# Final output tail: transposes, evacuation copies and stores split into three parts shared by PE, ACT, DVE and SP

A Trainium2 kernel in raw Bass, reviewed for correctness before it was run.

## The reference

~~~python
import jax, jax.numpy as jnp
from jax import lax
import numpy as np
D_MODEL = 1024
BATCH = 1
SEQ = 512
DEPTH = 4
CHUNK = 64
N_MIXERS = 3
CONV_A_WIDTH = 31
CONV_C_WIDTH = 3
SGU_BLOCK = 128
SGU_HEADS = 8
SGU_WIDTH = 2 * D_MODEL
SGU_GROUP = SGU_WIDTH // SGU_HEADS
D_FF = -(-8 * D_MODEL // (3 * 256)) * 256
D_PLE = 256
ALPHA = (2 * DEPTH) ** 0.25
BETA = (8 * DEPTH) ** -0.25
LN_EPS = 1e-5
N_A = (DEPTH + 2) // 3
N_B = (DEPTH + 1) // 3
N_C = DEPTH // 3
kernel_name = "interleaved_conv_sgu_shortconv_deepnorm_trunk"
def layer_norm(x, g, b):
    xf = x.astype(jnp.float32)
    mu = jnp.mean(xf, axis=-1, keepdims=True)
    xc = xf - mu
    var = jnp.mean(xc * xc, axis=-1, keepdims=True)
    y = xc * lax.rsqrt(var + LN_EPS) * g.astype(jnp.float32) + b.astype(jnp.float32)
    return y.astype(x.dtype)
def rms_norm(x, g):
    xf = x.astype(jnp.float32)
    y = xf * lax.rsqrt(jnp.mean(xf * xf, axis=-1, keepdims=True) + LN_EPS) * g.astype(jnp.float32)
    return y.astype(x.dtype)
def causal_depthwise_conv(x, w):
    k, c = w.shape
    return lax.conv_general_dilated(
        x, w[:, None, :].astype(x.dtype), window_strides=(1,), padding=[(k - 1, 0)],
        dimension_numbers=("NWC", "WIO", "NWC"), feature_group_count=c)
def mixer_conformer_conv(x, w_pw1, b_pw1, w_dw, b_dw, ln_g, ln_b, w_pw2):
    h = x @ w_pw1 + b_pw1
    a, g = jnp.split(h, 2, axis=-1)
    h = a * jax.nn.sigmoid(g)
    h = causal_depthwise_conv(h, w_dw) + b_dw
    h = jax.nn.silu(layer_norm(h, ln_g, ln_b))
    return h @ w_pw2
def mixer_sgu(x, w_in, b_in, ln_g, ln_b, w_s, b_s, w_out):
    bsz, seq, _ = x.shape
    z = jax.nn.gelu(x @ w_in + b_in)
    u, v = jnp.split(z, 2, axis=-1)
    v = layer_norm(v, ln_g, ln_b)
    v = v.reshape(bsz, seq // SGU_BLOCK, SGU_BLOCK, SGU_HEADS, SGU_GROUP)
    pos = jnp.arange(SGU_BLOCK) // CHUNK
    mask = pos[:, None] >= pos[None, :]
    w_m = jnp.where(mask[None], w_s, jnp.zeros_like(w_s))
    f = jnp.einsum("hts,bnshg->bnthg", w_m, v) + jnp.transpose(b_s)[None, None, :, :, None]
    return (u * f.reshape(bsz, seq, SGU_WIDTH)) @ w_out
def mixer_short_conv(x, w_in, w_conv, w_out):
    bg, cg, h = jnp.split(x @ w_in, 3, axis=-1)
    y = causal_depthwise_conv(cg * h, w_conv)
    return (bg * y) @ w_out
def swiglu(x, w_gate, w_up, w_down):
    return (jax.nn.silu(x @ w_gate) * (x @ w_up)) @ w_down
def setup_inputs(seed: int = 0) -> dict:
    key = jax.random.key(seed)
    ks = jax.random.split(key, 32)
    f32 = jnp.float32
    def nrm(k, shape, scale):
        return jax.random.normal(k, shape, f32) * scale
    D, E = D_MODEL, SGU_WIDTH
    return {
        "x": nrm(ks[0], (BATCH, SEQ, D), 1.0),
        "p": nrm(ks[1], (DEPTH, BATCH, SEQ, D_PLE), 1.0),
        "a_w_pw1": nrm(ks[2], (N_A, D, 2 * D), D ** -0.5),
        "a_b_pw1": nrm(ks[3], (N_A, 2 * D), 0.02),
        "a_w_dw": nrm(ks[4], (N_A, CONV_A_WIDTH, D), CONV_A_WIDTH ** -0.5),
        "a_b_dw": nrm(ks[5], (N_A, D), 0.02),
        "a_ln_g": 1.0 + nrm(ks[6], (N_A, D), 0.02),
        "a_ln_b": nrm(ks[7], (N_A, D), 0.02),
        "a_w_pw2": nrm(ks[8], (N_A, D, D), BETA * D ** -0.5),
        "b_w_in": nrm(ks[9], (N_B, D, 2 * E), D ** -0.5),
        "b_b_in": nrm(ks[10], (N_B, 2 * E), 0.02),
        "b_ln_g": 1.0 + nrm(ks[11], (N_B, E), 0.02),
        "b_ln_b": nrm(ks[12], (N_B, E), 0.02),
        "b_w_s": nrm(ks[13], (N_B, SGU_HEADS, SGU_BLOCK, SGU_BLOCK), SGU_BLOCK ** -0.5),
        "b_b_s": 1.0 + nrm(ks[14], (N_B, SGU_HEADS, SGU_BLOCK), 0.02),
        "b_w_out": nrm(ks[15], (N_B, E, D), BETA * E ** -0.5),
        "c_w_in": nrm(ks[16], (N_C, D, 3 * D), D ** -0.5),
        "c_w_conv": nrm(ks[17], (N_C, CONV_C_WIDTH, D), CONV_C_WIDTH ** -0.5),
        "c_w_out": nrm(ks[18], (N_C, D, D), BETA * D ** -0.5),
        "ln1_g": 1.0 + nrm(ks[19], (DEPTH, D), 0.02),
        "ln1_b": nrm(ks[20], (DEPTH, D), 0.02),
        "ln2_g": 1.0 + nrm(ks[21], (DEPTH, D), 0.02),
        "ln2_b": nrm(ks[22], (DEPTH, D), 0.02),
        "ffn_w_gate": nrm(ks[23], (DEPTH, D, D_FF), D ** -0.5),
        "ffn_w_up": nrm(ks[24], (DEPTH, D, D_FF), D ** -0.5),
        "ffn_w_down": nrm(ks[25], (DEPTH, D_FF, D), BETA * D_FF ** -0.5),
        "ple_w_gate": nrm(ks[26], (DEPTH, D, D), D ** -0.5),
        "ple_w_proj": nrm(ks[27], (DEPTH, D_PLE, D), D_PLE ** -0.5),
        "ple_norm_g": 1.0 + nrm(ks[28], (DEPTH, D), 0.02),
    }
def reference(x, p,
              a_w_pw1, a_b_pw1, a_w_dw, a_b_dw, a_ln_g, a_ln_b, a_w_pw2,
              b_w_in, b_b_in, b_ln_g, b_ln_b, b_w_s, b_b_s, b_w_out,
              c_w_in, c_w_conv, c_w_out,
              ln1_g, ln1_b, ln2_g, ln2_b,
              ffn_w_gate, ffn_w_up, ffn_w_down,
              ple_w_gate, ple_w_proj, ple_norm_g):
    for i in range(DEPTH):
        m, j = i % N_MIXERS, i // N_MIXERS
        if m == 0:
            h = mixer_conformer_conv(x, a_w_pw1[j], a_b_pw1[j], a_w_dw[j], a_b_dw[j],
                                     a_ln_g[j], a_ln_b[j], a_w_pw2[j])
        elif m == 1:
            h = mixer_sgu(x, b_w_in[j], b_b_in[j], b_ln_g[j], b_ln_b[j],
                          b_w_s[j], b_b_s[j], b_w_out[j])
        else:
            h = mixer_short_conv(x, c_w_in[j], c_w_conv[j], c_w_out[j])
        x = layer_norm(ALPHA * x + h, ln1_g[i], ln1_b[i])
        x = layer_norm(ALPHA * x + swiglu(x, ffn_w_gate[i], ffn_w_up[i], ffn_w_down[i]),
                       ln2_g[i], ln2_b[i])
        gate = jax.nn.sigmoid(x @ ple_w_gate[i])
        x = x + gate * rms_norm(p[i] @ ple_w_proj[i], ple_norm_g[i])
    return x
_drawn_inputs = setup_inputs
def setup_inputs(seed=0):
    import zlib
    import numpy as np
    out = dict(_drawn_inputs(seed))
    spreads = {}
    factors = {'a_b_pw1': 8.0,
     'a_b_dw': 8.0,
     'a_ln_g': 54.896,
     'a_ln_b': 55.532,
     'b_b_in': 8.0,
     'b_ln_g': 64.0,
     'b_ln_b': 64.0,
     'b_b_s': 64.0,
     'ple_norm_g': 3.228,
     'ln1_g': 3.374,
     'ln1_b': 3.429,
     'ln2_g': 3.327,
     'ln2_b': 3.459}
    for name, (base, spread) in spreads.items():
        noise = np.random.default_rng([zlib.crc32(name.encode()), seed]).standard_normal(out[name].shape)
        drawn = base * np.exp(spread * noise) if base else spread * noise
        out[name] = __import__('jax').numpy.asarray(drawn.astype(out[name].dtype))
    for name, factor in factors.items():
        out[name] = (out[name] * factor).astype(out[name].dtype)
    return out
~~~

## The kernel before

This version passed the check below.

Parts that the change does not touch are left out, as marked.

~~~python
from contextlib import ExitStack
import concourse.bass as bass
from concourse import mybir
ALU = mybir.AluOpType
ACT = mybir.ActivationFunctionType
F32 = mybir.dt.float32
F32R = mybir.dt.float32r
P = 128
BANK = 512
D_MODEL = 1024
SEQ = 512
DEPTH = 4
CHUNK = 64
X_COLS = 256
TAPS_A = 31
TAPS_C = 3
TAPS_PE = 27
TAP_PARTS = ((0, 14), (14, TAPS_PE))
TAPS_LAST = 10
DIAGS_A_UNIT = 3
SGU_BLOCK = 128
SGU_HEADS = 8
SGU_WIDTH = 2 * D_MODEL
D_FF = 2816
D_PLE = 256
ALPHA = (2 * DEPTH) ** 0.25
EPS = 1e-5
DT = D_MODEL // P
FT = D_FF // P
ET = SGU_WIDTH // P
TT = SEQ // P
PAD = TAPS_A - 1
UK = 2
RING = 6
TILES = 4
LEAD = 4
HALF = SEQ // 2
SKEW = 4
AHEAD = RING - SKEW
# ... lines 40 to 126 left out
ROWS = [("ln1_g", DEPTH), ("ln1_b", DEPTH), ("ln2_g", DEPTH), ("ln2_b", DEPTH), ("ple_norm_g", DEPTH),
# ... lines 128 to 130 left out
N_ROWS = 0
# ... lines 132 to 134 left out
ROW_TILES = -(-N_ROWS // P)
N_ROW_DMAS = sum((ROW0[_name] + _n * DT - 1) // P - ROW0[_name] // P + 1 for _name, _n in ROWS)
def trunk(nc, ins, out):
# ... lines 138 to 142 left out
    with ctx:
# ... lines 144 to 171 left out
        psum = ctx.enter_context(nc.psum_tensor("psum", [P, 8 * BANK], F32))
# ... lines 173 to 175 left out
        def tiles(t, m, n=1, width=SEQ):
            return t[:, m * width:(m + n) * width]
        def tile3(t, m, n, width=SEQ):
            return tiles(t, m, n, width).rearrange("p (n s) -> p n s", n=n)
        def many(ap, n):
# ... lines 181 to 216 left out
        HL = FT
        CONV_AT = 8 * SEQ
        CW = PAD + SEQ
        conv_x = h_f32[:, CONV_AT:CONV_AT + DT * CW].rearrange("p (m s) -> p m s", m=DT)
        CONV_Y = HL + 8
        PROJ, PROJ_SQ = DT, 0
        V_BIAS, ROW_SUM, B_S, W_T, W_S = HL + 10, HL + 14, HL + 16, HL + 18, HL + 20
# ... lines 224 to 229 left out
        SPLIT_LOW = CONV_AT + DT * CW
        SPLIT_HIGH = (CONV_Y + DT) * SEQ
        N_LOW = (HL * SEQ - SPLIT_LOW) // CW
        TAPS_AT = SPLIT_HIGH + (2 * TILES - N_LOW) * CW - HL * SEQ
        assert TAPS_AT + 2 * TAPS_A * DT <= HL * SEQ and 2 * TAPS_PE <= 2 * DT * SEQ // P
        def conv_split(i, part):
            at, slot = 0, 2 * i + part
            if slot < N_LOW:
# ... lines 238 to 245 left out
        taps_lo = h_f32[:, HL * SEQ + TAPS_AT + TAPS_A * DT:HL * SEQ + TAPS_AT + 2 * TAPS_A * DT]
        def diag(i, k, part):
            n, per = 2 * k + part, DT * SEQ // P
            t = ((a_hi, a_lo), (h_hi, h_lo))[i % 2][n // per]
            return t[:, n % per * P:(n % per + 1) * P]
        def taps_bank(s, i, h):
            return bank(s.taps_g, i) if i < 3 or h == 0 else bank(s.taps_g + 1, 1)
        MIX_FIRST = TILES
        MIX_SPLITS = (2 * TILES - 1, 3 * TILES - 1)
        def uf_hi(f):
            if f < MIX_FIRST:
                return tiles(h_lo, ROW_SUM - HL + f)
            return tiles(h_hi, f - MIX_FIRST) if f < MIX_FIRST + DT else tiles(h_lo, f - MIX_FIRST - DT)
        def following(s):
            return stages[stages.index(s) + 1]
        def lo_of_unit(u):
            return lo_ready, u + 1
        used = []
        for s in stages:
            for grp in s.groups:
                used += [grp.used(ku) for ku in range(grp.units)]
        def slot_freed(u):
            return pe_done, used[u - RING]
        def ffn_in(layer):
            return next(s for s in stages if s.kind == "ffn_in" and s.layer == layer)
        def sem(name):
            return ctx.enter_context(nc.semaphore(name))
        raw_landed = [sem(f"raw_landed{r}") for r in range(RING)]
        hi_ready = sem("hi_ready")
        lo_ready = sem("lo_ready")
        pe_done = sem("pe_done")
        x_hi_ready = sem("x_hi_ready")
        x_ready = sem("x_ready")
# ... lines 279 to 387 left out
        def _(sp):
            def load(u, parts):
                if u >= RING:
                    sp.wait_ge(*slot_freed(u))
                dst = raw_u[u % RING].rearrange("p (a n) -> p a n", a=UK)
                for to, view in parts:
                    sp.dma_start(dst[to], view).then_inc(raw_landed[u % RING], 16)
            def parts_of(s, grp, k0):
                rows, whole = slice(k0, k0 + UK), slice(None)
# ... lines 397 to 424 left out
            for s in stages:
                for grp in s.groups:
                    for ku in range(grp.units):
                        if s.kind == "ffn_out" and grp.index == 0 and ku == 9:
                            sp.wait_ge(pe_done, s.groups[0].mark)
                            sp.dma_start(p_raw.rearrange("p (t d) -> p t d", t=TT),
                                         ins["p"][s.layer, 0].rearrange("(t p) d -> p t d", p=P))\
                              .then_inc(p_landed, 16)
                        if grp.unit + ku < len(x_landed):
                            load_x(grp.unit + ku)
                        load(grp.unit + ku, parts_of(s, grp, ku * UK))
                        if grp.unit + ku == RING - 1:
                            load_rows()
                        if s.kind == "ple_gate" and s.layer == 0 and grp.index == 1 and ku == 1:
                            sp.wait_ge(pe_done, s.groups[0].mark)
                            sp.dma_start(tiles(h_f32, V_BIAS, 4), ins["b_b_in"][0:1, SGU_WIDTH:2 * SGU_WIDTH]
                                         .broadcast_to([P, SGU_WIDTH])).then_inc(sgu_landed, 16)
                            sp.dma_start(tiles(h_f32, B_S, 2), ins["b_b_s"].rearrange("a h t -> a (h t)")
                                         .broadcast_to([P, SGU_HEADS * SGU_BLOCK])).then_inc(sgu_landed, 16)
                            sp.dma_start(tiles(h_f32, W_S, 2).rearrange("p (h s) -> p h s", h=SGU_HEADS),
                                         ins["b_w_s"][0].rearrange("h t s -> t h s")).then_inc(sgu_landed, 16)
            for half in range(2):
                sp.wait_ge(out_copied, half + 1)
                sp.dma_start(out[0].rearrange("(t p) d -> p t d", p=P)[:, :, half * BANK:(half + 1) * BANK],
                             tile3(a_f32, TT * half, TT)).then_inc(out_landed, 16)
            sp.wait_ge(out_landed, 32)
        @block.gpsimd
        def _(pool):
            pool.memset(ident[:, :], 0.0).then_inc(const_ready, 1)
            pool.memset(ones[:, :], 1.0 / D_MODEL).then_inc(const_ready, 1)
            pool.wait_ge(const_ready, 1)
            pool.affine_select(out=ident[:, :], in_=ident[:, :], compare_op=ALU.not_equal, fill=1.0,
                               base=0, pattern=[[-1, P]], channel_multiplier=1).then_inc(const_ready, 1)
        @block.tensor
        def _(pe):
            pe.wait_ge(const_ready, 3)
            def turn_x(m):
                pe.wait_ge(x_landed[m * P // X_COLS], 16)
                if m >= TILES:
                    pe.wait_ge(xf_ready, m - TILES + 1)
                for t in range(TT):
                    last = pe.transpose(bank(1, m % TILES)[:, t * P:(t + 1) * P],
                                        x_in[:, t * D_MODEL + m * P:t * D_MODEL + (m + 1) * P], ident[:, :])
                last.then_inc(x_t_done, 1)
            def turn_rows():
                pe.wait_ge(row_landed, 16 * N_ROW_DMAS)
                pe.wait_ge(xf_ready, DT)
                for r in range(ROW_TILES):
                    k = min(P, N_ROWS - r * P)
                    pe.transpose(psum[:, TILES * BANK + r * P:TILES * BANK + r * P + k],
                                 h_f32[0:k, CONV_Y * SEQ + r * P:CONV_Y * SEQ + (r + 1) * P],
                                 ident[0:k, 0:k]).then_inc(prm_t_done, 1)
            def take_half(g):
                if g >= 2:
# ... lines 479 to 556 left out
            def conv_taps(s):
                c = s.layer // 3
                pe.wait_ge(pe_done, s.groups[-1].end())
                for i in range(TILES):
                    pe.wait_ge(conv_lo_ready, TILES * c + i + 1)
                    for h in range(2 if i == TILES - 1 else 1):
# ... lines 563 to 569 left out
                        for part, (k0, k1) in enumerate(TAP_PARTS):
                            if h == 0:
                                pe.wait_ge(diag_ready, 2 * (TILES * c + i) + part + 1)
                            for k in range(k0, k1):
                                last = tap(s, i, k, o, h * HALF, HALF if i == TILES - 1 else SEQ)
                                if h == 1 and k == TAPS_LAST:
                                    conv_stats(s, 0)
                            if i < TILES - 1 or part == 1:
                                last.then_inc(taps_done, 1)
                            if i == TILES - 2 and part == 0:
                                take_half(s.taps_g + 1)
# ... lines 581 to 587 left out
            def stats_half(s, h):
# ... lines 589 to 595 left out
                for j in range(TILES if h == 1 else 0):
                    pe.wait_ge(z_pair, 4 * s.norm + 2 * h + j // 2 + 1)
                    last = pe.matmul(sum_z, ones[:, :], hcol(tiles(xf, TILES + j), h), start=False, stop=(j == TILES - 1))
                last.then_inc(half_stats, 1)
                pe.wait_ge(half_sums, 3 * s.norm + h + 2)
                pe.matmul(sum_sq, ones[:, :], hcol(tiles(tmp, 4), h), start=True, stop=True).then_inc(half_stats, 1)
# ... lines 602 to 640 left out
            def last_group(s, grp):
# ... lines 642 to 661 left out
                half_by_tile(s, grp, grp.units - 1, 1, pe_done)
            def conv_mixer(s, grp, second, normed):
                take_half(grp.g)
                for ku in range(grp.units):
# ... lines 666 to 673 left out
                for ku in range(AHEAD):
                    pe.wait_ge(*lo_of_unit(second.unit + ku))
                    half_by_k(s, second, ku, 0)
                for ku in range(grp.units - 1):
                    half_by_k(s, grp, ku, 1, normed).then_inc(pe_done, 1)
                    if ku == 1:
                        centre_half(s, 0)
                half_by_tile(s, grp, grp.units - 1, 1, pe_done, normed)
                for ku in range(AHEAD, second.units):
                    pe.wait_ge(*lo_of_unit(second.unit + ku))
                    if ku < second.units - 1:
                        half_by_k(s, second, ku, 0)
                    else:
                        half_by_tile(s, second, ku, 0, half_done)
                centre_half(s, 1)
                for ku in range(second.units - 1):
                    half_by_k(s, second, ku, 1, between=(lambda: stats_half(s, 0)) if ku == 1 else None)\
                        .then_inc(pe_done, 1)
                half_by_tile(s, second, second.units - 1, 1, pe_done)
            def first_groups(s, grp, second, normed):
                take_half(grp.g)
                for ku in range(grp.units):
                    pe.wait_ge(*lo_of_unit(grp.unit + ku))
                    half_by_k(s, grp, ku, 0, normed, (lambda: stats_half(normed, 1)) if ku == 2 else None)
                take_half(second.g)
                for ku in range(AHEAD):
                    pe.wait_ge(*lo_of_unit(second.unit + ku))
                    half_by_k(s, second, ku, 0)
                for ku in range(grp.units - 1):
                    half_by_k(s, grp, ku, 1, normed).then_inc(pe_done, 1)
                half_by_tile(s, grp, grp.units - 1, 1, pe_done, normed)
                for ku in range(AHEAD):
                    half_by_k(s, second, ku, 1).then_inc(pe_done, 1)
                for ku in range(AHEAD, second.units):
                    pe.wait_ge(*lo_of_unit(second.unit + ku))
                    (unit_by_tile if ku == second.units - 1 else unit_by_k)(s, second, ku, False)
            def embed(s):
                name, count = freed[s.groups[0].g - 1]
                pe.wait_ge(by_name[name], count)
                pe.wait_ge(p_landed, 16 * (s.layer + 1))
                for k in range(2):
                    o = bank(s.groups[0].g + 1, k)
                    for t in range(TT):
                        last = pe.transpose(o[:, t * P:(t + 1) * P],
                                            p_raw[:, t * D_PLE + k * P:t * D_PLE + (k + 1) * P], ident[:, :])
                    last.then_inc(pt_done, 1)
            def turn_mix(s):
                take_half(s.table_g)
                pe.wait_ge(sgu_landed, 48)
                for h in range(SGU_HEADS):
                    last = pe.transpose(bank(s.table_g, 0, 2)[:, h * P:(h + 1) * P],
                                        tiles(h_f32, W_S, 2)[:, h * P:(h + 1) * P], ident[:, :])
                last.then_inc(ws_t_done, 1)
            def mix_rows(s):
                pe.wait_ge(ws_t_ready, 1)
                for i in range(2):
                    last = pe.matmul(bank(s.table_g, 2 + i), ones[:, :], tiles(h_f32, W_T + i), start=True, stop=True)
                last.then_inc(rowsum_done, 1)
            def mix(s, q):
                g = s.mix_g[q]
                take_half(g)
                pe.wait_ge(v_ready, TT)
                for f in range(TILES * q, TILES * (q + 1)):
                    head = f * P // (SGU_WIDTH // SGU_HEADS)
                    for t in range(TT):
                        last = pe.matmul(bank(g, f % TILES)[:, t * P:(t + 1) * P], v[:, t, f * P:(f + 1) * P],
                                         tiles(h_f32, W_T, 2)[:, head * P:(head + 1) * P], start=True, stop=True)
                    last.then_inc(mix_done, 1)
            def group(s, grp):
                if s.kind == "sgu_v" and grp.index == 0:
                    turn_mix(s)
                take_half(grp.g)
                for ku in range(grp.units):
                    pe.wait_ge(*lo_of_unit(grp.unit + ku))
                    if s.kind == "ffn_out" and grp.index == 0:
                        pe.wait_ge(hidden_ready, len(ffn_in(s.layer).groups) * s.layer + ku + 1)
                    if s.kind == "ple_proj" and grp.index == 0:
                        pe.wait_ge(pt_ready, 2 * (s.layer + 1))
# ... lines 752 to 767 left out
                    if s.kind == "mixer_out" and s.layer % 3 == 0:
                        if grp.index == 0:
                            conv_mixer(s, grp, s.groups[1], stages[stages.index(s) - 1])
                        continue
                    if s.kind in ("mixer_out", "ffn_out") and grp.index == 1:
                        take_half(grp.g)
                        last_group(s, grp)
                        continue
                    group(s, grp)
                    if s.kind == "sgu_u" and grp.index == 1:
                        mix(s, 0)
                    if s.kind == "sgu_u" and grp.index == 3:
                        mix(s, 1)
                if s.kind == "conv_in":
                    conv_taps(s)
            for half in range(2):
                g = stages[-1].groups[half].g
                pe.wait_ge(gate_ready, totals["gate"] - 2 + 2 * half)
                for m in range(TILES * half, TILES * (half + 1)):
                    pe.wait_ge(upd_ready, DT * (DEPTH - 1) + m + 1)
                    for t in range(TT):
                        last = pe.transpose(bank(g, t)[:, (m % TILES) * P:(m % TILES + 1) * P],
                                            xf[:, m * SEQ + t * P:m * SEQ + (t + 1) * P], ident[:, :])
                last.then_inc(out_t_done, 1)
        @block.scalar
        def _(act):
            own = Steps(act, act_step)
            act.wait_ge(const_ready, 3)
            def split(u):
                act.wait_ge(raw_landed[u % RING], 32 * (u // RING + 1))
                act.copy(hi_u[u % RING], raw_u[u % RING]).then_inc(hi_ready, 1)
            split_end = [0]
            def split_to(end):
                for u in range(split_end[0], min(end, totals["unit"])):
                    split(u)
                split_end[0] = max(end, split_end[0])
            act.copy(ones_r[:, :], ones[:, :]).then_inc(prm_ready, 1)
            for m in range(DT):
                if m % UK == 0:
                    split_to(m // UK + 1)
                act.wait_ge(xf_ready, m + 1)
                act.copy(tiles(h_hi, m), tiles(xf, m)).then_inc(x_hi_ready, 1)
            split_to(RING)
            act.wait_ge(prm_t_done, ROW_TILES)
            act.copy(prm[:, 0:N_ROWS], psum[:, TILES * BANK:TILES * BANK + N_ROWS]).then_inc(prm_ready, 1)
            act.wait_ge(prm_ready, 2)
            def load_silu():
# ... lines 815 to 833 left out
            def conv_diag(s, i):
# ... lines 835 to 837 left out
                for part, (k0, k1) in enumerate(TAP_PARTS):
                    if i >= 2:
                        act.wait_ge(taps_done, 8 * c + 2 * (i - 2) + part + 1)
                    for k in range(k0, k1):
                        ins_ = diag_pair(s, i, k)
                    ins_.then_inc(diag_ready, 1)
            def conv_hi(s, i):
                act.copy(conv_split(i, 0), conv_x[:, TILES + i, :]).then_inc(conv_hi_ready, 1)
            def conv_squares(s):
                c = s.layer // 3
# ... lines 848 to 858 left out
            def embed(s, k):
                act.wait_ge(pt_done, 2 * s.layer + k + 1)
                act.copy(tiles(pt_hi, k), bank(s.groups[0].g + 1, k)).then_inc(pt_hi_ready, 1)
            def half_centre(s, h):
                act.wait_ge(y_centred, 2 * s.norm + h + 1)
                act.activation(hcol(mean, h), hcol(centre_bank(s, h), 0), ACT.Copy, scale=2.0)\
                    .then_inc(centre_kept, 1)
            def half_first_squares(s, h):
                act.wait_ge(z_centred, 2 * s.norm + h + 1)
                act.activation(tile3h(tmp, 0, 4, h), tile3h(xf, 0, 4, h), ACT.Square).then_inc(sq_first, 1)
            def half_squares(s, h):
                act.wait_ge(first_summed, 2 * s.norm + h + 1)
# ... lines 871 to 874 left out
            def half_moments(s, h):
                at = hcol(half_bank(s, h, 0), h if s.kind == "conv_in" else 0)
                act.wait_ge(half_stats, 2 * (2 * s.apply + h) + 1)
                act.activation(hcol(var, h), at, ACT.Square).then_inc(half_mean, 1)
                act.copy(hcol(mean, h), at).then_inc(half_mean, 1)
            def half_root(s, h):
                act.wait_ge(half_var, 2 * s.apply + h + 1)
# ... lines 882 to 921 left out
            def conv_norm(s):
                for h in range(2):
# ... lines 924 to 930 left out
                    for q in range(TILES):
                        half_affine_pair(s, h, q)
            def hi_of(ready, count, out, tile):
                act.wait_ge(ready, count)
                act.copy(out, tile).then_inc(x_hi_ready, 1)
            def ffn_in_epilogue(s, grp):
                hidden = slice(2 * SEQ * grp.index, 2 * SEQ * (grp.index + 1))
                act.wait_ge(pe_done, grp.tile(1))
                if grp.index == 0:
                    act.activation(by_halves(tmp, 2 * (grp.g % 2)), pair_banks(grp.g, 0), ACT.Silu).then_inc(gate_ready, 1)
                else:
                    act.activation(tiles(tmp, 2 * (grp.g % 2), 2), bank(grp.g, 0, 2), ACT.Silu).then_inc(gate_ready, 1)
                act.wait_ge(prod_ready, s.prod0 + grp.index + 1)
                act.copy(h_hi[:, hidden], tiles(tmp, 4, 2)).then_inc(prod_hi, 1)
            def epilogue(s, grp):
                g = grp.g
                if s.kind == "ffn_in":
                    ffn_in_epilogue(s, grp)
                if s.kind == "conv_in":
                    for i in range(2):
                        act.wait_ge(pe_done, grp.tile(2 + i))
                        ins_ = act.activation(tiles(tmp, 2 * (g % 2) + i), bank(g, 2 + i), ACT.Sigmoid,
                                              bias=col("a_b_pw1", 2 * (s.layer // 3) + 1, 2 * grp.index + i))
                        own.add(ins_) if i == 0 else ins_.then_inc(gate_ready, 1)
                    if grp.index == 0:
                        act.copy(taps_hi, prm_taps(s)).then_inc(taps_hi_ready, 1)
                    if grp.index == 3:
                        conv_diag(s, 1)
# ... lines 959 to 966 left out
                if s.kind == "short_in":
                    act.wait_ge(pe_done, grp.tile(1))
                    act.copy(tiles(tmp, 2 * (g % 2), 2), bank(g, 0, 2)).then_inc(gate_ready, 1)
                if s.kind == "short_gate":
                    act.wait_ge(prod_ready, s.prod0 + grp.index + 1)
                    for m in range(TILES * grp.index, TILES * (grp.index + 1)):
                        act.copy(tiles(a_hi, m), tiles(h_f32, CONV_Y + m)).then_inc(x_hi_ready, 1)
                if s.kind == "sgu_u":
                    for j in range(TILES):
                        f = TILES * grp.index + j
                        act.wait_ge(pe_done, grp.tile(j))
# ... lines 978 to 980 left out
                    if grp.index in (1, 3):
                        for f in range(MIX_FIRST) if grp.index == 1 else range(MIX_FIRST, ET):
                            hi_of(uf_ready, f + 1, uf_hi(f), tiles(tmp, 4 + f % 2))
                            if f in MIX_SPLITS:
                                split_more(2)
                if s.kind == "sgu_v":
                    act.wait_ge(vsum_ready, grp.index + 1)
                    vq = v[:, :, grp.index * BANK:(grp.index + 1) * BANK]
                    act.activation(vq, vq, ACT.Gelu_apprx_tanh).then_inc(gelu_v, 1)
                    if grp.index == 3:
                        act.wait_ge(vvar_ready, 1)
                        act.activation(small[:, 104:108], small[:, 104:108], ACT.Sqrt).then_inc(vstd_ready, 1)
                if s.kind == "ple_gate":
                    if grp.index == 1:
                        act.wait_ge(upd_ready, DT * s.layer + TILES)
                    for h in range(2):
                        act.wait_ge(pe_done, grp.tile(2 * h + 1))
                        if grp.index == 0:
                            act.activation(by_halves(tmp, 2 * h), pair_banks(g, h), ACT.Sigmoid).then_inc(gate_ready, 1)
                        else:
                            act.activation(tiles(tmp, 2 * h, 2), bank(g, 2 * h, 2), ACT.Sigmoid).then_inc(gate_ready, 1)
                    if s.layer < DEPTH - 1:
                        for m in range(TILES * grp.index, TILES * (grp.index + 1)):
                            hi_of(upd_ready, DT * s.layer + m + 1, tiles(h_hi, m), tiles(xf, m))
            def proj_squares(s, i):
                act.wait_ge(proj_freed, 2 * s.layer + i + 1)
                act.activation(tiles(a_f32, PROJ_SQ + TILES * i, 4), tiles(a_f32, PROJ + TILES * i, 4), ACT.Square)\
                    .then_inc(proj_sq, 1)
            def mixer_out(s):
                first, last = s.groups
                if s.layer % 3 == 0:
# ... lines 1012 to 1055 left out
                    ffn_out_first(s) if s.groups[0].index == 0 else ffn_out_last(s)
                    continue
                if s.kind == "ple_proj":
                    ple_proj(s)
                    continue
                for grp in s.groups:
                    if s.kind == "conv_in" and grp.index > 0:
                        for u in range(split_end[0], grp.unit + grp.units + LEAD):
                            split_with_diags(s, u)
                            if u == s.groups[3].unit + s.groups[3].units + 1:
                                act.wait_ge(prod_ready, s.prod0 + 3)
                                conv_hi(s, 0)
                                conv_hi(s, 1)
                    split_to(grp.unit + grp.units + LEAD)
                    epilogue(s, grp)
            for half in range(2):
                act.wait_ge(out_t_done, half + 1)
                act.copy(tiles(a_f32, TT * half, TT), bank(stages[-1].groups[half].g, 0, TT)).then_inc(out_copied, 1)
        @block.vector
        def _(dve):
            own = Steps(dve, dve_step)
            def lo_of(ready, count, out_lo, x, out_hi):
                dve.wait_ge(ready, count)
                dve.tensor_tensor(out_lo, x, out_hi.bitcast(F32), ALU.subtract).then_inc(x_ready, 1)
            lo_end = [0]
            def weight_lo(u):
                dve.wait_ge(hi_ready, u + 1)
                dve.tensor_tensor(lo_u[u % RING], raw_u[u % RING], hi_u[u % RING].bitcast(F32), ALU.subtract)\
                   .then_inc(lo_ready, 1)
            def lo_to(end):
                for u in range(lo_end[0], min(end, totals["unit"])):
                    weight_lo(u)
                lo_end[0] = max(end, lo_end[0])
            def lo_more(n=1):
                lo_to(lo_end[0] + n)
            for m in range(0, DT, UK):
                for i in range(m, m + UK):
                    dve.wait_ge(x_t_done, i + 1)
                    dve.tensor_copy(tiles(xf, i), bank(1, i % TILES)).then_inc(xf_ready, 1)
                lo_to(m // UK + 1)
                for i in range(m, m + UK):
# ... lines 1097 to 1102 left out
            def norm_centre_sum(z):
# ... lines 1104 to 1106 left out
                dve.tensor_tensor(ysum[:, :], tiles(tmp, 4), tiles(tmp, 5), ALU.add).then_inc(ysum_ready, 1)
            def conv_sum(total, part, *waits):
                for ready, count in waits:
                    dve.wait_ge(ready, count)
                own.settle(back=1)
                own.add(dve.tensor_tensor(total, total, part, ALU.add))
            def conv_evict(s, i, h=None):
                z, o = tiles(h_f32, CONV_Y + TILES + i), taps_bank(s, i, h or 0)
                part = (lambda ap: ap) if h is None else (lambda ap: hcol(ap, h))
                dve.wait_ge(taps_done, 8 * (s.layer // 3) + (2 * i + 2 if h is None else 7 + h))
                dve.tensor_tensor(part(z), part(o), part(z), ALU.add).then_inc(z_ready, 1)
            def conv_sums_of(s):
                c = s.layer // 3
# ... lines 1120 to 1175 left out
            def enter_half(s, grp, h):
                for q in range(2):
                    if h == 0:
                        dve.wait_ge(enter_done, TILES * (s.layer // 3) + 2 * q + 2)
                    else:
                        dve.wait_ge(pe_done, grp.tile(2 * q + 1))
# ... lines 1182 to 1188 left out
            def last_enter(s, grp):
                for q in range(2):
                    dve.wait_ge(pe_done, grp.tile(2 * q + 1))
# ... lines 1192 to 1216 left out
            def half_evict(s, grp, h):
                own.settle()
                for q in range(2):
                    if h == 0:
                        dve.wait_ge(half_done, TILES * s.norm + 2 * q + 2)
                    else:
                        dve.wait_ge(pe_done, grp.tile(2 * q + 1))
# ... lines 1224 to 1342 left out
            def rms_sum(s):
# ... lines 1344 to 1348 left out
                own.settle()
                dve.tensor_tensor(tiles(a_f32, sq), tiles(a_f32, sq), tiles(a_f32, sq + 1), ALU.add).then_inc(rms_sums, 1)
            def rms_scale(s):
                dve.wait_ge(rms_done, s.layer + 1)
# ... lines 1353 to 1363 left out
            def proj_out(s, i):
                dve.wait_ge(pe_done, s.groups[i].end())
                dve.tensor_copy(tiles(a_f32, PROJ + TILES * i, 4), bank(s.groups[i].g, 0, 4)).then_inc(proj_freed, 1)
            def convolve(s, m0, w_name, w0, first, end, taps, bias, fresh=True, lo_end_at=0):
                for k in range(first, end):
                    if k > first and (k - first) % 3 == 0:
# ... lines 1370 to 1381 left out
            def gated_input(s, grp):
                gate = tiles(tmp, 2 * (grp.g % 2), 2)
                dve.wait_ge(gate_ready, s.gate0 + grp.index + 1)
                for i in range(2):
                    m = 2 * grp.index + i
# ... lines 1387 to 1391 left out
            def ffn_in_epilogue(s, grp):
# ... lines 1393 to 1398 left out
                dve.wait_ge(pe_done, grp.tile(3))
                dve.wait_ge(gate_ready, s.gate0 + grp.index + 1)
                if grp.index == 0:
                    dve.tensor_tensor(by_halves(tmp, 4), pair_banks(grp.g, 1), by_halves(tmp, 2 * (grp.g % 2)), ALU.mult)\
                       .then_inc(prod_ready, 1)
                else:
                    dve.tensor_tensor(prod, bank(grp.g, 2, 2), gate, ALU.mult).then_inc(prod_ready, 1)
                dve.wait_ge(prod_hi, n + 1)
                dve.tensor_tensor(h_lo[:, hidden], prod, h_hi[:, hidden].bitcast(F32), ALU.subtract)\
                   .then_inc(hidden_ready, 1)
            def epilogue(s, grp):
# ... lines 1410 to 1415 left out
                if s.kind == "short_in":
                    m0 = 2 * grp.index
                    dve.wait_ge(gate_ready, s.gate0 + grp.index + 1)
                    dve.wait_ge(pe_done, grp.end())
                    dve.tensor_tensor(conv_x[:, m0:m0 + 2, PAD:PAD + SEQ], banks3(g, 2, 2),
# ... lines 1421 to 1475 left out
                                          ALU.mult).then_inc(rowsum_saved, 1)
                        dve.wait_ge(rowsum_saved, 1)
                    dve.wait_ge(pe_done, grp.end())
                    dve.tensor_tensor(vq, banks3(g, 0, 4), many(tiles(h_f32, V_BIAS + q), 4), ALU.add)\
                       .then_inc(vsum_ready, 1)
                    dve.wait_ge(gelu_v, q + 1)
                    for t in range(TT):
                        own.add(dve.bn_stats(small[:, t * 24 + q * 6:t * 24 + q * 6 + 6], v[:, t, q * BANK:(q + 1) * BANK]))
                    if q == 3:
                        sgu_norm()
                if s.kind == "sgu_u" and grp.index == 1:
                    sgu_gate(s, 0, MIX_FIRST)
                if s.kind == "sgu_u" and grp.index == 3:
                    sgu_gate(s, MIX_FIRST, ET)
                if s.kind == "ple_gate":
                    for j in range(TILES + 1):
                        m = TILES * grp.index + j
                        if j < TILES:
                            dve.wait_ge(gate_ready, s.gate0 + 2 * grp.index + j // 2 + 1)
                            own.add(dve.scalar_tensor_tensor(tiles(tmp, j), tiles(a_f32, PROJ + m),
                                                             col("ple_norm_g", s.layer, m), tiles(tmp, j),
                                                             ALU.mult, ALU.mult))
                            own.settle()
                            dve.tensor_tensor(tiles(xf, m), tiles(xf, m), tiles(tmp, j), ALU.add).then_inc(upd_ready, 1)
                        if j >= 1 and s.layer < DEPTH - 1:
                            lo_of(x_hi_ready, s.out0 + m, tiles(h_lo, m - 1), tiles(xf, m - 1), tiles(h_hi, m - 1))
            def sgu_norm():
                own.settle()
                mv = small[:, 96:104].rearrange("p (t c) -> p t c", t=TT)
                for t in range(TT):
                    own.add(dve.bn_aggr(small[:, 96 + 2 * t:98 + 2 * t], small[:, t * 24:(t + 1) * 24]))
                own.settle()
                dve.tensor_scalar(small[:, 104:108], mv[:, :, 1], EPS, None, ALU.add).then_inc(vvar_ready, 1)
                dve.wait_ge(vstd_ready, 1)
# ... lines 1510 to 1555 left out
                if s.kind == "mixer_out":
                    mixer_out(s)
                    continue
                if s.kind == "ffn_out":
                    ffn_out_first(s) if s.groups[0].index == 0 else ffn_out_last(s)
                    continue
                if s.kind == "ple_proj":
                    ple_proj(s)
                    continue
                if s.kind == "sgu_v":
                    turn_mix(s)
                for grp in s.groups:
                    if s.kind != "conv_in" or grp.index == 0:
                        lo_to(grp.unit + grp.units + LEAD)
                    epilogue(s, grp)
_INS = ["x", "p", "a_w_pw1", "a_b_pw1", "a_w_dw", "a_b_dw", "a_ln_g", "a_ln_b", "a_w_pw2",
        "b_w_in", "b_b_in", "b_ln_g", "b_ln_b", "b_w_s", "b_b_s", "b_w_out",
        "c_w_in", "c_w_conv", "c_w_out", "ln1_g", "ln1_b", "ln2_g", "ln2_b",
        "ffn_w_gate", "ffn_w_up", "ffn_w_down", "ple_w_gate", "ple_w_proj", "ple_norm_g"]
def kernel(**inputs):
    import numpy as _np
    import concourse.bacc as _bacc
    from concourse.bass_utils import run_bass_kernel_spmd as _run
    nc = _bacc.Bacc("TRN2", target_bir_lowering=False, num_devices=1)
    arrays, ins = {}, {}
    for name in _INS:
        a = _np.ascontiguousarray(inputs[name])
        arrays[f"in_{name}_dram"] = a
        ins[name] = nc.dram_tensor(f"in_{name}_dram", a.shape, mybir.dt.from_np(a.dtype), kind="ExternalInput").ap()
    out = nc.dram_tensor("out_0_dram", (1, SEQ, D_MODEL), F32, kind="ExternalOutput").ap()
    trunk(nc, ins, out)
# ... lines 1587 to 1589 left out
~~~

## The change

The change shortens the end of the kernel. The first four output tiles are transposed before the last weight unit of the final gate group, copied out by the Vector engine and stored while the remaining work runs. The last four tiles follow in two pairs, with the final group's sigmoids issued tile by tile. The copy of the last pair is shared between the Scalar and Vector engines so that the closing store starts sooner.

~~~diff
--- before.py
+++ after.py
@@ -259,8 +259,17 @@
         def following(s):
             return stages[stages.index(s) + 1]
         def lo_of_unit(u):
             return lo_ready, u + 1
+        OUT_PARTS = ((0, 4), (4, 2), (6, 2))
+        def out_sb(m0, n):
+            half, c = m0 // TILES, m0 % TILES * P
+            return tile3(a_f32, TT * half, TT)[:, :, c:c + n * P]
+        def out_bank(m):
+            return stages[-1].groups[0 if m < TILES + 2 else 1].g, m % TILES if m < TILES else m % 2
+        def out_psum(m0, n, t0=0, n_t=TT):
+            g, c = out_bank(m0)
+            return bank(g, t0, n_t).rearrange("p (t d) -> p t d", t=n_t)[:, :, c * P:(c + n) * P]
         used = []
         for s in stages:
             for grp in s.groups:
                 used += [grp.used(ku) for ku in range(grp.units)]
@@ -442,13 +451,13 @@
                             sp.dma_start(tiles(h_f32, B_S, 2), ins["b_b_s"].rearrange("a h t -> a (h t)")
                                          .broadcast_to([P, SGU_HEADS * SGU_BLOCK])).then_inc(sgu_landed, 16)
                             sp.dma_start(tiles(h_f32, W_S, 2).rearrange("p (h s) -> p h s", h=SGU_HEADS),
                                          ins["b_w_s"][0].rearrange("h t s -> t h s")).then_inc(sgu_landed, 16)
-            for half in range(2):
-                sp.wait_ge(out_copied, half + 1)
-                sp.dma_start(out[0].rearrange("(t p) d -> p t d", p=P)[:, :, half * BANK:(half + 1) * BANK],
-                             tile3(a_f32, TT * half, TT)).then_inc(out_landed, 16)
-            sp.wait_ge(out_landed, 32)
+            for part, (m0, n) in enumerate(OUT_PARTS):
+                sp.wait_ge(out_copied, (1, 2, 4)[part])
+                sp.dma_start(out[0].rearrange("(t p) d -> p t d", p=P)[:, :, m0 * P:(m0 + n) * P], out_sb(m0, n))\
+                  .then_inc(out_landed, 16)
+            sp.wait_ge(out_landed, 16 * len(OUT_PARTS))
         @block.gpsimd
         def _(pool):
             pool.memset(ident[:, :], 0.0).then_inc(const_ready, 1)
             pool.memset(ones[:, :], 1.0 / D_MODEL).then_inc(const_ready, 1)
@@ -689,8 +698,20 @@
                 for ku in range(second.units - 1):
                     half_by_k(s, second, ku, 1, between=(lambda: stats_half(s, 0)) if ku == 1 else None)\
                         .then_inc(pe_done, 1)
                 half_by_tile(s, second, second.units - 1, 1, pe_done)
+            def turn_out(part):
+                m0, n = OUT_PARTS[part]
+                if part == 1:
+                    pe.wait_ge(out_copied, 1)
+                pe.wait_ge(gate_ready, totals["gate"] + (-2, 2, 2)[part])
+                for m in range(m0, m0 + n):
+                    g, c = out_bank(m)
+                    pe.wait_ge(upd_ready, DT * (DEPTH - 1) + m + 1)
+                    for t in range(TT):
+                        last = pe.transpose(bank(g, t)[:, c * P:(c + 1) * P],
+                                            xf[:, m * SEQ + t * P:m * SEQ + (t + 1) * P], ident[:, :])
+                last.then_inc(out_t_done, 1)
             def first_groups(s, grp, second, normed):
                 take_half(grp.g)
                 for ku in range(grp.units):
                     pe.wait_ge(*lo_of_unit(grp.unit + ku))
@@ -705,8 +726,10 @@
                 for ku in range(AHEAD):
                     half_by_k(s, second, ku, 1).then_inc(pe_done, 1)
                 for ku in range(AHEAD, second.units):
                     pe.wait_ge(*lo_of_unit(second.unit + ku))
+                    if s is stages[-1] and ku == second.units - 1:
+                        turn_out(0)
                     (unit_by_tile if ku == second.units - 1 else unit_by_k)(s, second, ku, False)
             def embed(s):
                 name, count = freed[s.groups[0].g - 1]
                 pe.wait_ge(by_name[name], count)
@@ -779,17 +802,10 @@
                     if s.kind == "sgu_u" and grp.index == 3:
                         mix(s, 1)
                 if s.kind == "conv_in":
                     conv_taps(s)
-            for half in range(2):
-                g = stages[-1].groups[half].g
-                pe.wait_ge(gate_ready, totals["gate"] - 2 + 2 * half)
-                for m in range(TILES * half, TILES * (half + 1)):
-                    pe.wait_ge(upd_ready, DT * (DEPTH - 1) + m + 1)
-                    for t in range(TT):
-                        last = pe.transpose(bank(g, t)[:, (m % TILES) * P:(m % TILES + 1) * P],
-                                            xf[:, m * SEQ + t * P:m * SEQ + (t + 1) * P], ident[:, :])
-                last.then_inc(out_t_done, 1)
+            turn_out(1)
+            turn_out(2)
         @block.scalar
         def _(act):
             own = Steps(act, act_step)
             act.wait_ge(const_ready, 3)
@@ -992,9 +1008,12 @@
                         act.activation(small[:, 104:108], small[:, 104:108], ACT.Sqrt).then_inc(vstd_ready, 1)
                 if s.kind == "ple_gate":
                     if grp.index == 1:
                         act.wait_ge(upd_ready, DT * s.layer + TILES)
-                    for h in range(2):
+                    for j in range(TILES if s is stages[-1] and grp.index == 1 else 0):
+                        act.wait_ge(pe_done, grp.tile(j))
+                        act.activation(tiles(tmp, j), bank(g, j), ACT.Sigmoid).then_inc(gate_ready, 1)
+                    for h in range(0 if s is stages[-1] and grp.index == 1 else 2):
                         act.wait_ge(pe_done, grp.tile(2 * h + 1))
                         if grp.index == 0:
                             act.activation(by_halves(tmp, 2 * h), pair_banks(g, h), ACT.Sigmoid).then_inc(gate_ready, 1)
                         else:
@@ -1067,11 +1086,12 @@
                                 conv_hi(s, 0)
                                 conv_hi(s, 1)
                     split_to(grp.unit + grp.units + LEAD)
                     epilogue(s, grp)
-            for half in range(2):
-                act.wait_ge(out_t_done, half + 1)
-                act.copy(tiles(a_f32, TT * half, TT), bank(stages[-1].groups[half].g, 0, TT)).then_inc(out_copied, 1)
+            act.wait_ge(out_t_done, 2)
+            act.copy(out_sb(*OUT_PARTS[1]), out_psum(*OUT_PARTS[1])).then_inc(out_copied, 1)
+            act.wait_ge(out_t_done, 3)
+            act.copy(out_sb(*OUT_PARTS[2])[:, 0:2], out_psum(*OUT_PARTS[2], 0, 2)).then_inc(out_copied, 1)
         @block.vector
         def _(dve):
             own = Steps(dve, dve_step)
             def lo_of(ready, count, out_lo, x, out_hi):
@@ -1487,12 +1507,16 @@
                     sgu_gate(s, 0, MIX_FIRST)
                 if s.kind == "sgu_u" and grp.index == 3:
                     sgu_gate(s, MIX_FIRST, ET)
                 if s.kind == "ple_gate":
+                    by_tile = s is stages[-1] and grp.index == 1
+                    if by_tile:
+                        dve.wait_ge(out_t_done, 1)
+                        dve.tensor_copy(out_sb(*OUT_PARTS[0]), out_psum(*OUT_PARTS[0])).then_inc(out_copied, 1)
                     for j in range(TILES + 1):
                         m = TILES * grp.index + j
                         if j < TILES:
-                            dve.wait_ge(gate_ready, s.gate0 + 2 * grp.index + j // 2 + 1)
+                            dve.wait_ge(gate_ready, s.gate0 + 2 * grp.index + (j if by_tile else j // 2) + 1)
                             own.add(dve.scalar_tensor_tensor(tiles(tmp, j), tiles(a_f32, PROJ + m),
                                                              col("ple_norm_g", s.layer, m), tiles(tmp, j),
                                                              ALU.mult, ALU.mult))
                             own.settle()
@@ -1567,8 +1591,10 @@
                 for grp in s.groups:
                     if s.kind != "conv_in" or grp.index == 0:
                         lo_to(grp.unit + grp.units + LEAD)
                     epilogue(s, grp)
+            dve.wait_ge(out_t_done, 3)
+            dve.tensor_copy(out_sb(*OUT_PARTS[2])[:, 2:4], out_psum(*OUT_PARTS[2], 2, 2)).then_inc(out_copied, 1)
 _INS = ["x", "p", "a_w_pw1", "a_b_pw1", "a_w_dw", "a_b_dw", "a_ln_g", "a_ln_b", "a_w_pw2",
         "b_w_in", "b_b_in", "b_ln_g", "b_ln_b", "b_w_s", "b_b_s", "b_w_out",
         "c_w_in", "c_w_conv", "c_w_out", "ln1_g", "ln1_b", "ln2_g", "ln2_b",
         "ffn_w_gate", "ffn_w_up", "ffn_w_down", "ple_w_gate", "ple_w_proj", "ple_norm_g"]
~~~

## The check

The check is the build for the chip, then a run in the instruction-level simulator with its race detector on. The run must end, and the outputs must be finite and agree with the reference within bounds. The ways it can end:

A. it passes
B. a data race: two accesses to the same memory (SBUF, PSUM or DRAM) that nothing orders, a PSUM bank conflict among them
C. a semaphore race: a wait that different increments can meet, or an increment or clear that is not ordered with a wait and can change what the wait sees
D. deadlock or hang: instructions wait on each other for ever, whether the build finds the cycle, the simulator stops, or the run times out
E. NaN or inf turns up in an output or on the way
F. wrong values: finite, but they differ from the reference by more than the check allows
G. a read of memory that was never written or still holds another tile's data, or an access out of bounds
H. the build refuses the kernel: no space, an operand or instruction that the hardware rules do not allow, or a check of the builder such as low-precision accumulation
I. the chip stops the program with an error

## The review, before the run

**Gate counts.** In the last stage, group 0 gives two `gate_ready` increments and group 1 now gives four, so the final value is `totals["gate"] + 2`. `turn_out` waits for offsets `(-2, 2, 2)`. DVE waits for `gate0 + 2 + j + 1`, which is gate0+3 to gate0+6. These agree. ACT still waits for `upd_ready` of group 0 before it reuses `tmp`.

**Early transpose, deadlock.** `turn_out(0)` needs `upd_ready` for tiles 0 to 3. DVE gives those in the group 0 epilogue. Before that epilogue, `lo_to(grp.unit + grp.units + LEAD)` has already split every unit of group 1. DVE waits for `out_t_done` 1 only in the group 1 epilogue, and PE raises it before the last unit. No cycle appears. It relies on the last stage going through `first_groups`, which the `by_halves`/`pair_banks` reads of group 0 support.

**PSUM.**
- Part 0 goes into group 0's banks after its sigmoids (`totals - 2`).
- Part 1 overwrites those banks after `pe.wait_ge(out_copied, 1)`.
- Part 2 goes into group 1's banks after all four tile sigmoids.
- The last two copies read t = 0, 1 on ACT and t = 2, 3 on DVE, so they use separate banks.
- The open accumulation of group 1 is in other banks than the part 0 transposes, so its has_written bits survive.

**SBUF.** Part 0 fills `a_f32` tiles 0 to 3 while one unit of group 1 remains. If the gate's moving operand lies in `a_hi`, that unit reads tiles 6 and 7, and the earlier reads precede `out_t_done` on PE. `PROJ` starts at tile 8 and is not touched. Parts 1 and 2 use disjoint columns of tiles 4 to 7.

**Indices.** `out_bank` gives columns 0 and 1 for tiles 4, 5 and for 6, 7. `out_sb` gives offsets 0 and 256 in half 1. The shapes match, including the `[:, 0:2]` and `[:, 2:4]` splits. `out_landed` reaches 48.

**`out_copied`, the least trusted place.** Before the change ACT alone raised it. Now four increments come from two engines:
- DVE, part 0
- ACT, part 1 (after `out_t_done` 2)
- ACT, part 2 first half (after `out_t_done` 3)
- DVE, part 2 second half (after `out_t_done` 3)

SP waits for `(1, 2, 4)[part]`. The value 1 is safe, because part 1's transposes wait for it and everything later follows. The value 4 needs all four increments.

The value 2 is meant to say that ACT has copied part 1. After `turn_out(1)`, PE goes on to `turn_out(2)`, which waits for `gate_ready` and `upd_ready` but not for `out_copied` 2. It then raises `out_t_done` to 3. DVE may run its part 2 copy and move `out_copied` from 1 to 2 while ACT is still in its part 1 copy. SP's second wait would then be met by the wrong increment, and its DMA would read tiles 4 and 5 of the output before ACT has written them.

In likely timing ACT wins. Its copy of 1024 elements takes about 1 µs by the ScalarE cycle formula. DVE must first see eight more fp32 transposes and then copy 512 elements in about 0.66 µs. The values would therefore probably be right in the simulator. However, no instruction orders the two increments, and the race detector judges order rather than luck. A semaphore per copying engine, or a PE wait on `out_copied` 2 before part 2, would close it.

The visible older semaphores avoid this: counts shared by several DMAs are awaited in full (48 for `sgu_landed`), and the visible compute counts each come from one engine.

Chances: A 18%, B 9%, C 63%, D 3%, E 1%, F 3%, G 1%, H 1%, I 1%.

Forecast: C

## The result

The version failed with a semaphore race.

~~~text
SemaphoreRace: DVE (I-23092) increments semaphore 182:out_copied from 2 to 3 and is not ordered after SP (I-1400)'s wait for it >= 2, which can be met by Activation (I-19560) (incremented it to 2) and also by this update: on hardware the wait may pass after either.
~~~

## The repair

A later version passed the same check. Against the failing version:

~~~diff
--- before.py
+++ after.py
@@ -348,18 +348,19 @@
         x_landed = [sem(f"x_landed{c}") for c in range(D_MODEL // X_COLS)]
         row_landed = sem("row_landed")
         const_ready = sem("const_ready")
         prm_t_done = sem("prm_t_done")
         prm_ready = sem("prm_ready")
         x_t_done = sem("x_t_done")
         xf_ready = sem("xf_ready")
         out_t_done = sem("out_t_done")
         out_copied = sem("out_copied")
+        out_last = sem("out_last")
         out_landed = sem("out_landed")
         dve_step = sem("dve_step")
         act_step = sem("act_step")
         by_name = {"prod_ready": prod_ready, "gate_ready": gate_ready, "proj_freed": proj_freed, "gelu_u": gelu_u,
                    "vsum_ready": vsum_ready, "y_ready": y_ready, "z_pair": z_pair, "z_ready": z_ready,
                    "rowsum_saved": rowsum_saved, "uf_ready": uf_ready}
         block = ctx.enter_context(nc.Block())
         class Steps:
             def __init__(self, eng, s):
@@ -447,19 +448,19 @@
                         if s.kind == "ple_gate" and s.layer == 0 and grp.index == 1 and ku == 1:
                             sp.wait_ge(pe_done, s.groups[0].mark)
                             sp.dma_start(tiles(h_f32, V_BIAS, 4), ins["b_b_in"][0:1, SGU_WIDTH:2 * SGU_WIDTH]
                                          .broadcast_to([P, SGU_WIDTH])).then_inc(sgu_landed, 16)
                             sp.dma_start(tiles(h_f32, B_S, 2), ins["b_b_s"].rearrange("a h t -> a (h t)")
                                          .broadcast_to([P, SGU_HEADS * SGU_BLOCK])).then_inc(sgu_landed, 16)
                             sp.dma_start(tiles(h_f32, W_S, 2).rearrange("p (h s) -> p h s", h=SGU_HEADS),
                                          ins["b_w_s"][0].rearrange("h t s -> t h s")).then_inc(sgu_landed, 16)
             for part, (m0, n) in enumerate(OUT_PARTS):
-                sp.wait_ge(out_copied, (1, 2, 4)[part])
+                sp.wait_ge(*((out_copied, part + 1) if part < 2 else (out_last, 2)))
                 sp.dma_start(out[0].rearrange("(t p) d -> p t d", p=P)[:, :, m0 * P:(m0 + n) * P], out_sb(m0, n))\
                   .then_inc(out_landed, 16)
             sp.wait_ge(out_landed, 16 * len(OUT_PARTS))
         @block.gpsimd
         def _(pool):
             pool.memset(ident[:, :], 0.0).then_inc(const_ready, 1)
             pool.memset(ones[:, :], 1.0 / D_MODEL).then_inc(const_ready, 1)
             pool.wait_ge(const_ready, 1)
             pool.affine_select(out=ident[:, :], in_=ident[:, :], compare_op=ALU.not_equal, fill=1.0,
@@ -1084,19 +1085,19 @@
                             if u == s.groups[3].unit + s.groups[3].units + 1:
                                 act.wait_ge(prod_ready, s.prod0 + 3)
                                 conv_hi(s, 0)
                                 conv_hi(s, 1)
                     split_to(grp.unit + grp.units + LEAD)
                     epilogue(s, grp)
             act.wait_ge(out_t_done, 2)
             act.copy(out_sb(*OUT_PARTS[1]), out_psum(*OUT_PARTS[1])).then_inc(out_copied, 1)
             act.wait_ge(out_t_done, 3)
-            act.copy(out_sb(*OUT_PARTS[2])[:, 0:2], out_psum(*OUT_PARTS[2], 0, 2)).then_inc(out_copied, 1)
+            act.copy(out_sb(*OUT_PARTS[2])[:, 0:2], out_psum(*OUT_PARTS[2], 0, 2)).then_inc(out_last, 1)
         @block.vector
         def _(dve):
             own = Steps(dve, dve_step)
             def lo_of(ready, count, out_lo, x, out_hi):
                 dve.wait_ge(ready, count)
                 dve.tensor_tensor(out_lo, x, out_hi.bitcast(F32), ALU.subtract).then_inc(x_ready, 1)
             lo_end = [0]
             def weight_lo(u):
                 dve.wait_ge(hi_ready, u + 1)
@@ -1587,19 +1588,19 @@
                     ple_proj(s)
                     continue
                 if s.kind == "sgu_v":
                     turn_mix(s)
                 for grp in s.groups:
                     if s.kind != "conv_in" or grp.index == 0:
                         lo_to(grp.unit + grp.units + LEAD)
                     epilogue(s, grp)
             dve.wait_ge(out_t_done, 3)
-            dve.tensor_copy(out_sb(*OUT_PARTS[2])[:, 2:4], out_psum(*OUT_PARTS[2], 2, 2)).then_inc(out_copied, 1)
+            dve.tensor_copy(out_sb(*OUT_PARTS[2])[:, 2:4], out_psum(*OUT_PARTS[2], 2, 2)).then_inc(out_last, 1)
 _INS = ["x", "p", "a_w_pw1", "a_b_pw1", "a_w_dw", "a_b_dw", "a_ln_g", "a_ln_b", "a_w_pw2",
         "b_w_in", "b_b_in", "b_ln_g", "b_ln_b", "b_w_s", "b_b_s", "b_w_out",
         "c_w_in", "c_w_conv", "c_w_out", "ln1_g", "ln1_b", "ln2_g", "ln2_b",
         "ffn_w_gate", "ffn_w_up", "ffn_w_down", "ple_w_gate", "ple_w_proj", "ple_norm_g"]
 def kernel(**inputs):
     import numpy as _np
     import concourse.bacc as _bacc
     from concourse.bass_utils import run_bass_kernel_spmd as _run
     nc = _bacc.Bacc("TRN2", target_bir_lowering=False, num_devices=1)
~~~

## Which parts matter

Each of these was run through the same check:

- only the part of the repair at lines 357 to 357 (from `out_landed = sem("out_landed")`) of the failing version: failed with a semaphore race, as before
- the repair without its part at lines 456 to 456 (from `sp.wait_ge(out_copied, (1, 2, 4)[part])`) of the failing version: deadlocked ("DeadlockException: Deadlock detected! / simulate(): machine quiescent with 5 timeline(s) still parked — deadlock: /   core 0 I-1402: parked on SemWait { wait: SyncWait { sync_type: semaphore, id: 182, ant_name: Some("out_copied"), wait_mode: sem_ge_imm, wait_value: Some(4), wait_reg: None }, receive_overhead_ns: 0 }")
- the repair without its part at lines 1093 to 1093 (from `act.copy(out_sb(*OUT_PARTS[2])[:, 0:2], out_psum(*OUT_PARTS[2], 0, 2))`) of the failing version: deadlocked ("DeadlockException: Deadlock detected! / simulate(): machine quiescent with 5 timeline(s) still parked — deadlock: /   core 0 I-1402: parked on SemWait { wait: SyncWait { sync_type: semaphore, id: 183, ant_name: Some("out_last"), wait_mode: sem_ge_imm, wait_value: Some(2), wait_reg: None }, receive_overhead_ns: 0 }")
- the repair without its part at lines 1596 to 1596 (from `dve.tensor_copy(out_sb(*OUT_PARTS[2])[:, 2:4], out_psum(*OUT_PARTS[2],`) of the failing version: failed with a semaphore race, as before

## Why

**The fault.** In the failing version four increments from two engines reach `out_copied`, and SP waits for `(1, 2, 4)[part]`:

- DVE raises it after the part 0 copy.
- ACT raises it after the part 1 copy, once `out_t_done` is 2.
- ACT raises it after its half of part 2, once `out_t_done` is 3.
- DVE raises it after the other half of part 2, once `out_t_done` is 3.

SP's wait for 2 is meant to say that ACT has copied part 1, output tiles 4 and 5. Nothing holds the DVE tail copy back until then. PE ends `turn_out(1)`, which raises `out_t_done` to 2, and goes on to `turn_out(2)`. That call waits for `gate_ready` and `upd_ready`, but the wait on `out_copied` stands only under `if part == 1:`. So `out_t_done` can reach 3 while ACT is still in the part 1 copy. DVE may then raise `out_copied` from 1 to 2, and SP would start the part 1 store on the wrong increment.

In the simulated run ACT came first. The message says that ACT incremented the semaphore to 2 and that DVE took it from 2 to 3. The checker objects because the DVE update is not ordered after SP's wait for `>= 2` and could have met it too.

The other two waits are sound. The wait for 1 can be met only by DVE's part 0 copy, because ACT's part 1 copy needs `out_t_done` 2, and PE gives that only after its own wait for `out_copied` 1. The passing version keeps this wait. The wait for 4 needs every increment, so their order does not matter.

**The repair.** A new semaphore, `out_last`, takes both increments of part 2, and SP's third wait becomes `out_last` at 2. `out_copied` now has two increments, DVE's part 0 and then ACT's part 1, with the second ordered after the first through PE. The wait for 2 can be met only when ACT has finished. ACT and DVE still reach `out_last` in either order, but the wait asks for their sum. This cures the fault; it does not merely quiet the check.

**Which lines matter.**

- Declaring the semaphore alone changes nothing: the race is as before.
- Leaving DVE's tail increment on `out_copied` leaves the race as before. Moving this line is what removes the race.
- Without the SP line, SP hangs at `out_copied` 4. The two remaining increments end at 2, and nothing later in any engine's code raises it.
- Without the ACT line, SP hangs at `out_last` 2, since only DVE raises it. No semaphore race was reported there, which fits: ACT's two increments come from one engine, in order.

So, in this repair, the SP and ACT lines keep the counts whole once DVE's increment has moved. A smaller variant would move only DVE's increment and let SP wait for `out_copied` 3 and `out_last` 1 (not run).

**What is not settled.** The runs do not show how wide the window is, or whether the wrong order would ever occur in practice. The failing run ended with the race, and no comparison of its output values is shown.

## On a chip

It could do harm: if DVE's increment came first, the part 1 store could read the `a_f32` columns of tiles 4 and 5 before ACT had written them, and output columns 512 to 767 could then be wrong with nothing raised by the code. This rests on the code and on the Trainium skill's architecture overview, which says that engines run in parallel and are ordered only through semaphores; the likely timing favours ACT, and no chip run is shown.

## The review in hindsight

The forecast was right in letter and place. The step that decided it was listing the four increments of `out_copied` by engine and asking of each wait value which increments could meet it. The review then followed PE from `turn_out(1)` into `turn_out(2)` and found that it waits "for `gate_ready` and `upd_ready` but not for `out_copied` 2", so the DVE tail copy could supply the second increment.

It also kept probable timing apart from order. It estimated that ACT would win, and the message confirms this for the simulated run: ACT incremented to 2, DVE from 2 to 3. It still forecast a failure, because no instruction orders the two.

Its suggested cures, a semaphore per copying engine or a PE wait on `out_copied` 2 before part 2, are not the repair that was run. Both are consistent with the evidence but not run.

## What to carry to other kernels

When a change makes a second engine increment a semaphore that one engine used to own, list every increment and ask, for each waited value, which sets of increments could reach it. A wait for the full total needs every increment, whatever their order; for a wait on an intermediate value, check that the increments beyond the intended ones are ordered after them. That the right increment arrives first in a simulated run does not satisfy the check. When an increment moves to another semaphore, recount every wait on both, since two of the partial repairs here hung on counts that nothing could complete.
